# A change to a kernel

A Trainium2 kernel in raw Bass for eight cores. Each change is traced through the code before it is run; then its result is given, and at the end why.

## The inputs

From the reference program:

~~~python
D_MODEL = 1024
BATCH = 8
SEQ = 8192
DEPTH = 1
N_META = 16
BLOCK = 128
PAD = BLOCK - N_META
HG_HEADS = 4
HG_K = 128
HG_V = 128
HG_KW = HG_HEADS * HG_K
HG_VW = HG_HEADS * HG_V
SUB = 16
ATT_HEADS = 8
ATT_KV_HEADS = 2
HEAD_DIM = 64
ATT_QW = ATT_HEADS * HEAD_DIM
ATT_KVW = ATT_KV_HEADS * HEAD_DIM
WINDOW = 128
ROPE_THETA = 10000.0
N_BRANCH = 2
D_FF = ((-(-8 * D_MODEL // 3) + 255) // 256) * 256
EPS = 1e-5
ALPHA = (2.0 * DEPTH) ** 0.25
BETA = (8.0 * DEPTH) ** -0.25
SPLIT_SIZES = (HG_KW, HG_KW, HG_VW, HG_VW, ATT_QW, ATT_KVW, ATT_KVW, N_BRANCH * D_MODEL)
IN_W = sum(SPLIT_SIZES)
kernel_name = "hgrn2_swa_sink_hybrid_deepnorm"
def setup_inputs(seed: int = 0) -> dict:
    key = jax.random.key(seed)
    ks = jax.random.split(key, 18)
    f32 = jnp.float32
    nrm = lambda k, shape, s: jax.random.normal(k, shape, f32) * s
    return {
        "x": nrm(ks[0], (BATCH, SEQ, D_MODEL), 1.0),
        "meta_tokens": nrm(ks[1], (N_META, D_MODEL), 1.0),
        "ln_emb_g": 1.0 + nrm(ks[2], (D_MODEL,), 0.02),
        "ln_emb_b": nrm(ks[3], (D_MODEL,), 0.02),
        "w_in": nrm(ks[4], (DEPTH, D_MODEL, IN_W), D_MODEL ** -0.5),
        "hg_lower_bounds": nrm(ks[5], (DEPTH + 1, HG_KW), 0.1),
        "hg_norm_g": 1.0 + nrm(ks[6], (DEPTH, HG_V), 0.02),
        "attn_sinks": nrm(ks[7], (DEPTH, ATT_HEADS), 0.5),
        "w_branch_hg": nrm(ks[8], (DEPTH, HG_VW, D_MODEL), HG_VW ** -0.5),
        "w_branch_attn": nrm(ks[9], (DEPTH, ATT_QW, D_MODEL), ATT_QW ** -0.5),
        "w_out": nrm(ks[10], (DEPTH, D_MODEL, D_MODEL), BETA * D_MODEL ** -0.5),
        "ln1_g": 1.0 + nrm(ks[11], (DEPTH, D_MODEL), 0.02),
        "ln1_b": nrm(ks[12], (DEPTH, D_MODEL), 0.02),
        "w_ffn_in": nrm(ks[13], (DEPTH, D_MODEL, 2 * D_FF), D_MODEL ** -0.5),
        "w_ffn_out": nrm(ks[14], (DEPTH, D_FF, D_MODEL), BETA * D_FF ** -0.5),
        "ln2_g": 1.0 + nrm(ks[15], (DEPTH, D_MODEL), 0.02),
        "ln2_b": nrm(ks[16], (DEPTH, D_MODEL), 0.02),
    }
~~~

## The kernel

This version passes the check below. Parts that the changes do not touch are left out, as marked.

~~~python
import math
from contextlib import ExitStack
import numpy as np
import concourse.bass as bass
import concourse.mybir as mybir
from concourse.bass_utils import run_bass_kernel_spmd
F32 = mybir.dt.float32
BF16 = mybir.dt.bfloat16
AF = mybir.ActivationFunctionType
ALU = mybir.AluOpType
AX = mybir.AxisListType
D = 1024
SEQ = 8192
NTILES = SEQ // 128 + 1
N_META = 16
PAD = 112
IN_W = 4864
WA = 2816
D_FF = 2816
NJ = D_FF // 128
EPS = 1e-5
ALPHA = 2.0 ** 0.25
NCORES = 8
DMA_SCRATCH = 4096
BASE = 4224
TOP = 229344
class Buf:
    __slots__ = ("name", "w", "r", "lo", "hi", "phase", "met")
    def __init__(self, name, lo=0, hi=0, phase=0):
        self.name = name
        self.w = None
        self.r = []
        self.lo = lo
        self.hi = hi
        self.phase = phase
        self.met = False
class Bank(Buf):
    __slots__ = ("i", "left")
    def __init__(self):
        Buf.__init__(self, "bank")
        self.i = None
        self.left = 0
class Op:
    __slots__ = ("eng", "fn", "deps", "idx", "milestone", "semval", "dma", "dmacount", "reads", "writes",
                 "cost", "part", "left", "after", "ready", "banks", "kb", "tab", "port")
    def __init__(self, eng, fn, dma, reads, writes):
        self.eng = eng
        self.fn = fn
        self.deps = {}
        self.milestone = False
        self.semval = None
        self.dma = dma
        self.dmacount = None
        self.reads = list(reads)
        self.writes = list(writes)
COST = {"pe": 1.73, "act": 0.6, "dve": 0.69, "pool": 0.8, "sp": 0.33}
HOP = 0.15
LAND = 2.0
RATE = {"sp": 250.0, "pool": 190.0}
RING = 2
SPARE = 2
TABLES = ("et", "el", "st")
SWITCH = 1.28
def arrange(ops, slots):
    bufs = {}
    for n, o in enumerate(ops):
        o.idx = n
        o.deps = {}
# ... lines 69 to 84 left out
        o.deps.pop(id(o), None)
        o.left = len(o.deps)
        o.after = []
        o.ready = 0.0
        o.banks = []
        for b in list(o.reads) + list(o.writes):
            if isinstance(b, Bank) and b not in o.banks:
                o.banks.append(b)
                b.left += 1
# ... lines 94 to 96 left out
    for o in ops:
        if o.banks:
            parts[o.part] = parts.get(o.part, 0) + 1
    free = [0.0] * 8
    held = [False] * 8
# ... lines 102 to 109 left out
    out = []
    while len(out) < len(ops):
        oldest = min(parts) if parts else 0
        pick = None
        for e in Sched.ENGS:
            for o in ready[e]:
                at = max(clock[e], o.ready)
                if o.port:
                    at = max(at, port)
                if o.dma is not None and e == "pool":
                    at = max(at, landed[e][-RING])
                need = sum(1 for b in o.banks if b.i is None)
                if need:
                    idle = sorted(free[i] for i in range(8) if not held[i])
                    if len(idle) < need + (0 if o.part == oldest else SPARE):
                        continue
                    at = max(at, idle[need - 1])
                if o.tab is not None and o.tab not in table:
                    at += SWITCH
                key = (at, 0, o.idx)
# ... lines 130 to 134 left out
        for b in o.banks:
            if b.i is None:
                b.i = min((i for i in range(8) if not held[i]), key=lambda i: free[i])
                held[b.i] = True
        if o.tab is not None and o.tab not in table:
            table = [k for k in TABLES if o.tab in k][-1 if o.tab == "e" and table == "st" else 0]
        end = at + o.cost
        clock[e] = end
# ... lines 143 to 159 left out
        if o.banks:
            parts[o.part] -= 1
            if not parts[o.part]:
                del parts[o.part]
    for b in bufs.values():
        b.w = None
# ... lines 166 to 168 left out
        o.reads = [slots[b.i] if isinstance(b, Bank) else b for b in o.reads]
        o.writes = [slots[b.i] if isinstance(b, Bank) else b for b in o.writes]
    return out
class Sched:
    ENGS = ("pe", "act", "dve", "pool", "sp")
    def __init__(self):
        self.ops = []
        self.part = 0
        self.placed = []
        self.dma_counts = {}
    def op(self, eng, fn, reads=(), writes=(), dma=None, cost=None, kb=256, tab=None, port=None):
        o = Op(eng, fn, dma, reads, writes)
        o.kb = kb
        o.tab = tab
        o.port = (eng == "pool" and dma is None) if port is None else port
        o.cost = COST[eng] if cost is None else cost
        o.part = self.part
        for b in list(o.reads) + list(o.writes):
            if b.hi and not b.met:
                b.met = True
                for old in self.placed:
                    if old.phase < b.phase and old.met and old.lo < b.hi and b.lo < old.hi:
                        if old not in o.writes:
                            o.writes.append(old)
        self.ops.append(o)
        return o
    def resolve(self):
        self.dma_counts = {}
        for o in self.ops:
# ... lines 198 to 202 left out
            for b in writes:
                if b.w is not None and id(b.w) not in o.deps:
                    o.deps[id(b.w)] = (b.w, "WAW")
                for r in b.r:
# ... lines 207 to 218 left out
    def _needed(o, d, kind):
        return d.dma is not None or d.eng != o.eng or kind == "RAW" or o.eng != "pe"
    def finalize(self):
# ... lines 222 to 257 left out
        for o in self.ops:
            if o.dma is None and o.milestone:
                cnt[o.eng] += 1
                o.semval = cnt[o.eng]
    def emit(self, nc, block, sems, dma_sems):
        engobj = {"pe": "tensor", "act": "scalar", "dve": "vector", "pool": "gpsimd", "sp": "sync"}
        for eng in self.ENGS:
            myops = [o for o in self.ops if o.eng == eng]
            if not myops:
                continue
            def body(e, myops=myops, eng=eng):
                for o in myops:
                    for d in o.deps:
                        if d.dma is not None:
                            e.wait_ge(dma_sems[d.dma], 16 * d.dmacount)
                        else:
                            e.wait_ge(sems[d.eng], d.semval)
                    inst = o.fn(e)
                    if o.dma is not None:
                        inst.then_inc(dma_sems[o.dma], 16)
                    elif o.milestone:
                        inst.then_inc(sems[eng], 1)
            getattr(block, engobj[eng])(body)
class Region:
    def __init__(self, nc, S, lo, hi, phase):
        self.nc, self.S, self.at, self.hi, self.phase = nc, S, lo, hi, phase
    def one(self, name, shape, dt):
        n = (4 if dt == F32 else 2)
        for s in shape[1:]:
            n *= s
        n = -(-n // 32) * 32
        assert self.at + n <= self.hi, (name, self.at + n - self.hi)
        t = self.nc.alloc_sbuf_tensor_at(name, list(shape), dt, offset=self.at)
        self.lo = self.at
        self.at += n
        return t, self.buf(name)
    def buf(self, name):
        b = Buf(name, self.lo, self.at, self.phase)
        self.S.placed.append(b)
        return b
    def many(self, name, shape, dt, n):
        got = [self.one("%s_%d" % (name, i), shape, dt) for i in range(n)]
        return [t for t, _ in got], [b for _, b in got]
def flat(t):
    return t[:].rearrange("p a b -> p (a b)")
def build(NT=NTILES):
    nc = bass.Bass("TRN2", target_bir_lowering=False, dynamic_dma_scratch_size=DMA_SCRATCH)
    NOUT = (NT - 1) * 128
    def din(name, shape, dt=F32):
        return nc.dram_tensor(name, list(shape), dt, kind="ExternalInput").ap()
# ... lines 308 to 324 left out
    ln2_b = din("ln2_b", [1, D])
    rope_t = din("rope_t", [NTILES * 128, 128])
    cmat = din("cmat", [128, 640])
    out = nc.dram_tensor("y_out", [NOUT, D], F32, kind="ExternalOutput").ap()
    h_d = nc.dram_tensor("h_scr", [NTILES * 128, D], F32, kind="Internal").ap()
    hT_d = nc.dram_tensor("hT_scr", [NTILES, 128, 2048], BF16, kind="Internal").ap()
    oa_d = nc.dram_tensor("oa_scr", [NTILES * 128, D], BF16, kind="Internal").ap()
    h1_d = nc.dram_tensor("h1_scr", [NTILES * 128, D], F32, kind="Internal").ap()
    h1b_d = nc.dram_tensor("h1b_scr", [NTILES * 128, D], BF16, kind="Internal").ap()
    es = ExitStack()
    with es:
        sems = {e: es.enter_context(nc.semaphore("s_" + e)) for e in Sched.ENGS}
        ps = es.enter_context(nc.psum_tensor("ps", [128, 8, 512], F32))
        block = es.enter_context(nc.Block())
        SLOTS = [Buf("bank%d" % i) for i in range(8)]
        S = Sched()
        def psb(b):
            return ps[:, b.i, :]
        def psb16(b):
            return ps[:, b.i, :].bitcast(BF16)
        K = 1024
        R_MID = (BASE, BASE + 64 * K)
        R_A = (BASE + 64 * K, TOP)
        R_B = (BASE + 64 * K, BASE + 147 * K)
        R_F = (BASE + 147 * K, TOP)
        RM = Region(nc, S, BASE, BASE + 64 * K, 0)
# ... lines 351 to 357 left out
        RA = Region(nc, S, R_A[0], R_A[1], 0)
        WBLK = [(512, 512), (1024, 512), (2560, 256), (0, 512), (1536, 512), (2048, 512)]
# ... lines 360 to 364 left out
        hbf, Bhbf = RA.many("hbf", [128, D], BF16, 2)
        hT, BhT = [], []
        for i in range(2):
            t_, b_ = RA.one("hT_%d" % i, [128, 8, 256], BF16)
            hT.append(t_)
            BhT.append([b_, RA.buf("hT_%d_1" % i)])
        rt, Brt = RA.many("rt", [128, 128], F32, 3)
        Gemb, BG = RA.one("Gemb", [128, D], F32)
        Bemb, BB = RA.one("Bemb", [128, D], F32)
# ... lines 374 to 377 left out
        E, BE_ = RA.many("E", [128, 512], F32, 2)
# ... lines 379 to 381 left out
        dec, Bdec = RA.many("dec", [128, 8, 2], F32, 3)
        v_bf, Bv = RA.many("v_bf", [128, 512], BF16, 4)
        A_sb, BA_sb = RA.many("A_sb", [128, 4, 128], BF16, 2)
        gn, Bgn = RA.many("gn", [128, 512], F32, 2)
        sq, Bsq = RA.one("sq", [128, 4, 128], F32)
        T, BT = RA.one("T", [128, 4, 128], F32)
        Sbf, BSbf = RA.many("Sbf", [128, 4, 128], BF16, 2)
        t1, Bt1 = RA.one("t1", [128, 512], F32)
        t2, Bt2 = RA.one("t2", [128, 512], F32)
        oa, Boa = [], []
        for i in range(2):
            t_, b_ = RA.one("oa_%d" % i, [128, D], BF16)
            oa.append(t_)
            Boa.append([b_, RA.buf("oa"), RA.buf("oa")])
        qkr, Bqkr = [], []
        for i in range(2):
            t_, b_ = RA.one("qkr_%d" % i, [128, 640], BF16)
            qkr.append(t_)
            Bqkr.append([b_, RA.buf("qkr")])
        qkT, BqkT = RA.many("qkT", [128, 5, 128], BF16, 3)
        vaug, Bvaug = RA.many("vaug", [128, 2, 65], BF16, 4)
        kTm, BkTm = RA.one("kTm", [128, 32], BF16)
        vm, Bvm = RA.one("vm", [128, 2, 65], BF16)
        Ec, BEc = RA.many("Ec", [128, 2, 512], BF16, 2)
        Ep, BEp = RA.many("Ep", [128, 2, 512], BF16, 2)
        Em, BEm = RA.many("Em", [128, 512], BF16, 2)
        tk1, Btk1 = RA.one("tk1", [128, 128], F32)
        tk2, Btk2 = RA.one("tk2", [128, 128], F32)
        smask, Bsm = RA.one("smask", [128, 512], BF16)
        mask, Bmask = RA.one("mask", [128, 128], BF16)
        Bc = Bmask
        small = {}
        def sm(name, n, k=1):
            got = RA.many(name, [128, n], F32, k)
            return got if k > 1 else (got[0][0], got[1][0])
        nb, Bnb = sm("nb", 8, 2)
        bp, Bbp = sm("bp", 8, 2)
        c2, Bc2 = sm("c2", 4)
        nc2, _ = sm("nc2", 4)
        oc2, _ = sm("oc2", 4)
        lc2, _ = sm("lc2", 4)
        lb, Blb = sm("lb", 8)
        esink, Bes = sm("esink", 8)
        cneg, Bcn = sm("cneg", 4)
        ss, Bss = sm("ss", 4, 2)
        rsn, Brsn = sm("rsn", 4, 2)
        den, Bden = sm("den", 8, 2)
        rden, Brden = sm("rden", 8, 2)
        Dm, BDm = sm("Dm", 4, 2)
        st6, Bst6 = sm("st6", 12, 2)
        mv, Bmv = sm("mv", 2, 2)
        ve, Bve = sm("ve", 1, 2)
        rs, Brs = sm("rs", 1, 2)
        def bc(dst, src):
            return lambda e: e.dma_start(out=dst, in_=src.partition_broadcast(128))
        xs_ = x32[2]
        w_av = {}
        at = 0
        for c0, n in WBLK:
            w_av[c0] = w_a[:, at:at + 8 * n]
            at += 8 * n
        def load_win(c0):
            t = win[c0]
            S.op("pool", lambda e: e.dma_start(out=t[:].rearrange("p a b -> p (a b)"), in_=w_av[c0]),
                 reads=[BB], writes=[Bwin[c0]], dma="wa%d" % c0, cost=0.6, kb=4 * n)
        def load_tile(t):
            i = t % 3
            xb = x32[i]
            if t == 0:
                S.op("pool", lambda e: e.memset(xb[:], 0.0), writes=[Bx32[i]])
                S.op("sp", lambda e: e.dma_start(out=xb[PAD:128, :], in_=meta), reads=[Bx32[i]], writes=[Bx32[i]],
                     dma="x%d" % i, kb=64)
            else:
                S.op("sp", lambda e: e.dma_start(out=xb[:], in_=x[(t - 1) * 128:t * 128, :]), writes=[Bx32[i]],
                     dma="x%d" % i, kb=512)
            S.op("sp", lambda e: e.dma_start(out=rt[i][:], in_=rope_t[t * 128:(t + 1) * 128, :]), writes=[Brt[i]],
                 dma="rt%d" % i, kb=64)
        load_tile(0)
        S.op("sp", lambda e: e.dma_start(out=xs_[:, 0:640], in_=cmat), writes=[Bx32[2]], dma="c0", kb=384)
        S.op("sp", lambda e: e.dma_start(out=lb[:], in_=hg_lb), writes=[Blb], dma="c1", kb=8)
        S.op("sp", bc(Gemb[:], ln_emb_g), writes=[BG], dma="c3", kb=512)
        S.op("sp", bc(Bemb[:], ln_emb_b), writes=[BB], dma="c4", kb=512)
        S.op("sp", bc(esink[:], sinks), writes=[Bes], dma="c2", kb=8)
        for c0, n in WBLK[:3]:
            load_win(c0)
        S.op("dve", lambda e: e.tensor_copy(out=mask[:], in_=xs_[:, 0:128]), reads=[Bx32[2]], writes=[Bc])
        S.op("dve", lambda e: e.tensor_copy(out=smask[:], in_=xs_[:, 128:640]), reads=[Bx32[2]], writes=[Bsm])
        S.op("dve", lambda e: e.memset(cneg[:], -0.5), writes=[Bcn])
        S.op("dve", lambda e: e.tensor_tensor(out=c2[:], in0=lb[:, 0:4], in1=lb[:, 4:8], op=ALU.subtract),
             reads=[Blb], writes=[Bc2])
        S.op("act", lambda e: e.activation(out=c2[:], in_=c2[:], func=AF.Tanh, scale=0.5), reads=[Bc2], writes=[Bc2], tab="t")
        S.op("dve", lambda e: e.tensor_scalar(out=c2[:], in0=c2[:], scalar1=-0.25, scalar2=0.25, op0=ALU.mult,
                                              op1=ALU.add), reads=[Bc2], writes=[Bc2])
        S.op("dve", lambda e: e.tensor_scalar(out=nc2[:], in0=c2[:], scalar1=-1.0, scalar2=None, op0=ALU.mult),
             reads=[Bc2], writes=[Bc2])
        S.op("dve", lambda e: e.tensor_scalar(out=oc2[:], in0=c2[:], scalar1=-1.0, scalar2=1.0, op0=ALU.mult,
                                              op1=ALU.add), reads=[Bc2], writes=[Bc2])
        S.op("act", lambda e: e.activation(out=lc2[:], in_=c2[:], func=AF.Ln), reads=[Bc2], writes=[Bc2], cost=0.2, tab="l")
        S.op("act", lambda e: e.activation(out=esink[:], in_=esink[:], func=AF.Exp), reads=[Bes], writes=[Bes], tab="e")
        S.op("pool", lambda e: e.memset(T[:], 0.0), writes=[BT])
        for i in range(2):
            S.op("dve", (lambda e, i=i: e.memset(Em[i][:], 0.0)), writes=[BEm[i]])
        for i in range(4):
            S.op("dve", (lambda e, i=i: e.memset(vaug[i][:], 1.0)), writes=[Bvaug[i]])
        S.op("dve", lambda e: e.memset(dec[2][:], 1.0), writes=[Bdec[2]])
        S.op("dve", lambda e: e.memset(kTm[:], 0.0), writes=[BkTm])
        S.op("dve", lambda e: e.memset(zt[:], 0.0), writes=[Bzt])
        S.op("dve", lambda e: e.memset(vm[:], 0.0), writes=[Bvm])
        def turn(dst, src, reads, writes, name, kb):
            S.op("sp", lambda e: e.dma_start_transpose(out=dst, in_=src), reads=reads, writes=writes, dma=name, kb=kb)
        def layer_norm(k, b, Bb, G, BGt, Bt, BBt, eps, cn, Bcnt, sets):
            st, Bst, m, Bm, v_, Bv_, r, Br = sets
            def f(e):
                e.bn_stats(out=st[:, 0:6], in_=b[:, 0:512])
                return e.bn_stats(out=st[:, 6:12], in_=b[:, 512:1024])
            S.op("dve", f, reads=[Bb], writes=[Bst], cost=1.4)
            S.op("dve", lambda e: e.bn_aggr(out=m[:], in_=st[:]), reads=[Bst], writes=[Bm], cost=0.2)
            S.op("pool", lambda e: e.tensor_scalar(out=v_[:], in0=m[:, 1:2], scalar1=eps, scalar2=None, op0=ALU.add),
                 reads=[Bm], writes=[Bv_], cost=0.25)
            S.op("pool", lambda e: e.tensor_tensor(out=r[:], in0=v_[:], in1=cn, op=ALU.pow), reads=[Bv_, Bcnt],
                 writes=[Br], cost=0.58)
            S.op("dve", lambda e: e.scalar_tensor_tensor(out=b[:], in0=b[:], scalar=m[:, 0:1], in1=G[:],
                                                         op0=ALU.subtract, op1=ALU.mult),
                 reads=[Bb, Bm, BGt], writes=[Bb], cost=1.28, port=True)
            S.op("dve", lambda e: e.scalar_tensor_tensor(out=b[:], in0=b[:], scalar=r[:, 0:1], in1=Bt[:],
                                                         op0=ALU.mult, op1=ALU.add),
                 reads=[Bb, Br, BBt], writes=[Bb], cost=1.28, port=True)
        Bhd = [Buf("hd%d" % t) for t in range(NT)]
        BhTd = [Buf("hTd%d" % t) for t in range(NT)]
        BoTd = [Buf("oTd%d" % t) for t in range(NT)]
        Bh1d = [Buf("h1d%d" % t) for t in range(NT)]
        Bh1Td = [Buf("h1Td%d" % t) for t in range(NT)]
        def norm_tile(t, hb, slot):
            i, i2 = t % 3, t % 2
            xb = x32[i]
            layer_norm(i2, xb, Bx32[i], Gemb, BG, Bemb, BB, EPS, cneg[:, 0:1], Bcn,
                       (st6[i2], Bst6[i2], mv[i2], Bmv[i2], ve[i2], Bve[i2], rs[i2], Brs[i2]))
            if t > 0:
                S.op("sp", lambda e: e.dma_start(out=h_d[t * 128:(t + 1) * 128, :], in_=xb[:]), reads=[Bx32[i]],
                     writes=[Bhd[t]], dma="hs%d" % i, kb=512)
            S.op("act", lambda e: e.copy(out=hbf[i2][:], in_=xb[:]), reads=[Bx32[i]], writes=[Bhbf[i2]], cost=1.06)
            turn(hT[hb][:, :, slot * 128:(slot + 1) * 128], hbf[i2][:], [Bhbf[i2]], [BhT[hb][slot]],
                 "hT%d" % i2, 400)
        def head_proj(hb, nt, c0, hp, bk):
            n = nt * 128
            def f(e):
                inst = None
                for j in range(2):
                    col = (2 * hp + j) * 128
                    for c in range(8):
                        inst = e.matmul(psb(bk)[:, j * n:(j + 1) * n], win[c0][:, c, col:col + 128],
                                        hT[hb][:, c, 0:n], start=(c == 0), stop=(c == 7))
                return inst
            S.op("pe", f, reads=BhT[hb][0:nt] + [Bwin[c0]], writes=[bk], cost=0.95 * nt)
        def tok_proj(hb, slot, c0, n, bk):
            def f(e):
                inst = None
                for c in range(8):
                    inst = e.matmul(psb(bk)[:, 0:n], hT[hb][:, c, slot * 128:(slot + 1) * 128], win[c0][:, c, 0:n],
                                    start=(c == 0), stop=(c == 7))
                return inst
            S.op("pe", f, reads=[BhT[hb][slot], Bwin[c0]], writes=[bk], cost=1.73 * n / 512)
        def rec_prep(p, tiles):
            nt = len(tiles)
            hb = p % 2
            n2 = 2 * nt * 128
            g4 = 4 * nt
            d3 = p % 3
            for hp in range(2):
                bk = Bank()
                head_proj(hb, nt, 512, hp, bk)
                S.op("act", (lambda e, bk=bk, hp=hp: e.activation(
                    out=thf[hb][:, hp * n2:(hp + 1) * n2], in_=psb(bk)[:, 0:n2], func=AF.Tanh, scale=-0.5)),
                     reads=[bk], writes=[Bthf[hb]], tab="t")
            if p == 0:
                v4 = thf[hb][:, 0:2 * n2].rearrange("p (h t) -> p h t", h=4)
                S.op("dve", lambda e: e.memset(v4[:, :, 0:PAD], -1.0), reads=[Bthf[hb]], writes=[Bthf[hb]])
            n = nt * 128
            g2 = 2 * nt
            def three(a):
                return a.rearrange("p (g s) -> p g s", s=128)
            bE = [Bank(), Bank()]
            for hp in range(2):
# ... lines 565 to 567 left out
                def ln_fn(e, hp=hp, bk=bk):
                    inst = None
                    for j in range(2):
                        hh = 2 * hp + j
                        inst = e.activation(out=psb(bk)[:, j * n:(j + 1) * n], in_=thf[hb][:, hh * n:(hh + 1) * n],
                                            func=AF.Ln, scale=nc2[:, hh:hh + 1], bias=oc2[:, hh:hh + 1])
                    return inst
# ... lines 575 to 582 left out
                S.op("dve", (lambda e, gs=gs, mid=mid, hp=hp: e.tensor_tensor(
                    out=bp[hb][:, gs].rearrange("p (h t) -> p h t", t=nt),
                    in0=mid.rearrange("p (h t) a -> p h (t a)", t=nt),
                    in1=lc2[:, 2 * hp:2 * hp + 2].unsqueeze(2).to_broadcast([128, 2, nt]), op=ALU.add)),
                     reads=[Blnf[hp], Bc2], writes=[Bbp[hb]], cost=0.1)
                def e_fn(e, hp=hp):
                    inst = None
                    for g in range(g2):
                        a = slice(g * 128, (g + 1) * 128)
                        inst = e.activation(out=E[hp][:, a], in_=lnf[:, hp * n2 + g * 128:hp * n2 + (g + 1) * 128],
                                            func=AF.Exp, bias=nb[hb][:, hp * g2 + g:hp * g2 + g + 1])
                    return inst
                S.op("act", e_fn, reads=[Blnf[hp], Bnb[hb]], writes=[BE_[hp]], cost=0.32 * g2, tab="e")
                def en_fn(e, hp=hp):
                    inst = None
                    for g in range(g2):
                        a = slice(g * 128, (g + 1) * 128)
                        inst = e.activation(out=psb(bE[hp])[:, a],
                                            in_=lnf[:, hp * n2 + g * 128:hp * n2 + (g + 1) * 128],
                                            func=AF.Exp, scale=-1.0, bias=bp[hb][:, hp * g2 + g:hp * g2 + g + 1])
                    return inst
# ... lines 604 to 609 left out
                S.op("dve", (lambda e, hp=hp, gs=gs: e.scalar_tensor_tensor(
                    out=kx[hb][:, gs, :], in0=three(thf[hb][:, hp * n2:(hp + 1) * n2]), scalar=1.0,
                    in1=three(psb(bE[hp])[:, 0:n2]), op0=ALU.add, op1=ALU.mult)),
                     reads=[Bthf[hb], bE[hp]], writes=[Bkx[hb]])
            turn(kxT[hb][:, 0:g4, :], flat(kx[hb])[:, 0:g4 * 128], [Bkx[hb]], [BkxT[hb]], "kxT%d" % hb, 400)
            if p == 0:
                return
            for hp in range(2):
                gs = slice(hp * g2, (hp + 1) * g2)
                bk = Bank()
                head_proj(hb, nt, 0, hp, bk)
                S.op("act", (lambda e, bk=bk: e.activation(out=psb(bk)[:, 0:n2], in_=psb(bk)[:, 0:n2],
                                                           func=AF.Silu)), reads=[bk], writes=[bk], tab="s")
                S.op("dve", (lambda e, bk=bk, hp=hp, gs=gs: e.tensor_tensor(
                    out=qs[hb][:, gs, :], in0=three(psb(bk)[:, 0:n2]), in1=three(E[hp][:, 0:n2]), op=ALU.mult)),
                     reads=[bk, BE_[hp]], writes=[Bqs[hb]])
        def value_proj(p, t, slot):
            bk = Bank()
            tok_proj(p % 2, slot, 1024, 512, bk)
            S.op("act", lambda e: e.copy(out=v_bf[t % 4][:], in_=psb(bk)), reads=[bk], writes=[Bv[t % 4]])
        def gate_proj(p, t, slot):
            bk = Bank()
            i2 = t % 2
            tok_proj(p % 2, slot, 1536, 512, bk)
            S.op("act", lambda e: e.activation(out=gn[i2][:], in_=psb(bk), func=AF.Silu), reads=[bk],
                 writes=[Bgn[i2]], tab="s")
        def rope(t, bk, nh, dst, Bdst, u1, Bu1, u2, Bu2):
            r = rt[t % 3]
            def src():
                return psb(bk)[:, 0:nh * 64].rearrange("p (h d) -> p h d", d=64)
            u1v = u1[:, 0:nh * 64].rearrange("p (h d) -> p h d", d=64)
            def ordered(u):
                return u[:].rearrange("p (a j d) -> p a j d", a=2, j=4) if nh == 8 else u[:, 0:128]
            S.op("dve", lambda e: e.tensor_tensor(out=u1v, in0=src(),
                                                  in1=r[:, 0:64].unsqueeze(1).to_broadcast([128, nh, 64]),
                                                  op=ALU.mult),
                 reads=[bk, Brt[t % 3]], writes=[Bu1], cost=0.16 + 0.067 * nh)
            S.op("dve", lambda e: e.tensor_tensor(
                out=u2[:, 0:nh * 64].rearrange("p (h a d) -> p h a d", a=2, d=32),
                in0=psb(bk)[:, 0:nh * 64].rearrange("p (h a d) -> p h a d", a=2, d=32)[:, :, ::-1, :],
                in1=r[:, 64:128].rearrange("p (a d) -> p a d", a=2).unsqueeze(1).to_broadcast([128, nh, 2, 32]),
                op=ALU.mult),
                 reads=[bk, Brt[t % 3]], writes=[Bu2], cost=0.16 + 0.067 * nh)
            S.op("pool", lambda e: e.tensor_tensor(out=dst, in0=ordered(u1), in1=ordered(u2), op=ALU.add),
                 reads=[Bu1, Bu2], writes=[Bdst], cost=0.2 + 0.12 * nh)
        def keys(p, t, slot):
            i4 = t % 4
            bk = Bank()
            tok_proj(p % 2, slot, 2560, 256, bk)
            i2, i3 = t % 2, t % 3
            rope(t, bk, 2, qkr[i2][:, 512:640], Bqkr[i2][1], tk1, Btk1, tk2, Btk2)
            S.op("act", lambda e: e.copy(out=vaug[i4][:, :, 0:64],
                                         in_=psb(bk)[:, 128:256].rearrange("p (g d) -> p g d", d=64)),
                 reads=[bk], writes=[bk, Bvaug[i4]], cost=0.28)
            if t == 0:
                turn(qkT[0][:, 4:5, :], qkr[0][:, 512:640], [Bqkr[0][1]], [BqkT[0]], "qkT0", 100)
                S.op("dve", lambda e: e.tensor_copy(out=kTm[:, 0:16], in_=qkT[0][:, 4, PAD:128]), reads=[BqkT[0]],
                     writes=[BkTm])
                for g in range(2):
                    S.op("sp", (lambda e, g=g: e.dma_start(out=vm[32 * g:32 * g + 16, g, :],
                                                           in_=vaug[0][PAD:128, g, :])),
                         reads=[Bvaug[0], Bvm], writes=[Bvm], dma="vm%d" % g, kb=8)
        def queries(p, t, slot):
            bk = Bank()
            tok_proj(p % 2, slot, 2048, 512, bk)
            i2, i3 = t % 2, t % 3
            rope(t, bk, 8, qkr[i2][:, 0:512].rearrange("p (j a d) -> p a j d", a=2, d=64), Bqkr[i2][0],
                 t1, Bt1, t2, Bt2)
            turn(qkT[i3][:], qkr[i2][:], Bqkr[i2], [BqkT[i3]], "qkT%d" % i3, 300)
        def recur(p, t, slot, nt):
            hb, i2, i4 = p % 2, t % 2, t % 4
            vb = v_bf[i4]
            def gi(hh):
                return hh * nt + slot
            dn = dec[p % 3][:, 0:4 * nt, :].rearrange("p (h t) c -> p h t c", t=nt)[:, :, slot, :]
            if slot == 0:
                np_ = 1 if p <= 1 else 2
                pv = dec[(p - 1) % 3][:, 0:4 * np_, :].rearrange("p (h t) c -> p h t c", t=np_)[:, :, np_ - 1, :]
            else:
                pv = dec[p % 3][:, 0:4 * nt, :].rearrange("p (h t) c -> p h t c", t=nt)[:, :, slot - 1, :]
            S.op("pool", lambda e: e.tensor_tensor(out=Dm[i2][:].unsqueeze(2), in0=dn[:, :, 0:1], in1=pv[:, :, 1:2],
                                                   op=ALU.mult),
# ... lines 692 to 699 left out
                def a_fn(e):
                    inst = None
                    for hh in range(4):
                        kh, qh, c = kx[hb][:, gi(hh), :], qs[hb][:, gi(hh), :], hh * 128
                        e.matmul(psb(bA)[0:64, c:c + 64], kh[:, 0:64], qh[:, 0:64], start=True, stop=True)
                        e.matmul(psb(bA)[64:128, c:c + 64], zt[:], qh[:, 0:64], start=True, stop=True)
                        inst = e.matmul(psb(bA)[:, c + 64:c + 128], kh, qh[:, 64:128], start=True, stop=True)
                    return inst
# ... lines 708 to 713 left out
                def o1_fn(e):
                    inst = None
                    for hh in range(4):
                        inst = e.matmul(psb(bO)[:, hh * 128:(hh + 1) * 128], A_sb[i2][:, hh, :],
                                        vb[:, hh * 128:(hh + 1) * 128], start=(hh == 0), stop=False,
                                        skip_group_check=True)
                    return inst
                S.op("pe", o1_fn, reads=[BA_sb[i2], Bv[i4]], writes=[bO], cost=0.23)
                def o2_fn(e):
                    inst = None
                    for hh in range(4):
                        inst = e.matmul(psb(bO)[:, hh * 128:(hh + 1) * 128], qs[hb][:, gi(hh), :],
                                        Sbf[i2][:, hh, :], start=False, stop=(hh == 3), skip_group_check=True)
                    return inst
                S.op("pe", o2_fn, reads=[Bqs[hb], BSbf[i2]], writes=[bO], cost=0.23)
            bP = Bank()
            def p_fn(e):
                inst = None
                for hh in range(4):
                    inst = e.matmul(psb(bP)[:, hh * 128:(hh + 1) * 128], kxT[hb][:, gi(hh), :],
                                    vb[:, hh * 128:(hh + 1) * 128], start=True, stop=True)
                return inst
            S.op("pe", p_fn, reads=[BkxT[hb], Bv[i4]], writes=[bP], cost=0.23)
            S.op("dve", lambda e: e.tensor_tensor(out=flat(T), in0=flat(T), in1=psb(bP), op=ALU.add),
                 reads=[BT, bP], writes=[BT])
            if t == 0:
                return
            S.op("act", lambda e: e.activation(out=flat(sq), in_=psb(bO), func=AF.Square), reads=[bO],
                 writes=[bO, Bsq])
            S.op("dve", lambda e: e.tensor_tensor(out=gn[i2][:], in0=psb(bO), in1=gn[i2][:], op=ALU.mult),
# ... lines 744 to 751 left out
            S.op("pool", lambda e: e.tensor_tensor(out=oa[i2][:, 0:512].rearrange("p (h v) -> p h v", h=4),
# ... lines 753 to 755 left out
                 cost=1.05)
        def attend(t):
            i2, i4, p4 = t % 2, t % 4, (t - 1) % 4
            i3, p3 = t % 3, (t - 1) % 3
            qT2 = flat(qkT[i3])[:, 0:512]
            def scores(kk, Bk, Et, BEt, which):
                b0, b1 = Bank(), Bank()
                def f(e):
                    e.matmul(psb(b0), kk[0:64, :], qT2[0:64, :], start=True, stop=True)
                    return e.matmul(psb(b1), kk[64:128, :], qT2[64:128, :], start=True, stop=True)
                S.op("pe", f, reads=[Bk, BqkT[i3]], writes=[b0, b1], cost=0.33)
                for g, b in ((0, b0), (1, b1)):
                    S.op("act", (lambda e, g=g, b=b: e.activation(out=Et[:, g, :], in_=psb(b), func=AF.Exp,
                                                                  scale=0.125)), reads=[b], writes=[BEt], tab="e")
                Ev = Et[:].rearrange("p g (j q) -> p (g j) q", q=128)
                pat, base, mul = ([[0, 8], [1, 128]], 0, -1) if which == "cur" else ([[0, 8], [-1, 128]], -1, 1)
                S.op("pool", lambda e: e.affine_select(out=Ev, in_=Ev, pattern=pat, compare_op=ALU.is_ge, fill=0.0,
                                                       base=base, channel_multiplier=mul),
                     reads=[BEt], writes=[BEt], cost=1.1)
            has_prev = t >= 2
            if has_prev:
                scores(qkT[p3][:, 4, :], BqkT[p3], Ep[i2], BEp[i2], "prev")
            scores(qkT[i3][:, 4, :], BqkT[i3], Ec[i2], BEc[i2], "cur")
            bm = Bank()
            def m_fn(e):
                e.matmul(psb(bm)[0:32, :], kTm[0:64, :], qT2[0:64, :], start=True, stop=True)
                return e.matmul(psb(bm)[32:64, :], kTm[64:128, :], qT2[64:128, :], start=True, stop=True)
            S.op("pe", m_fn, reads=[BkTm, BqkT[i3]], writes=[bm], cost=0.33)
            S.op("act", lambda e: e.activation(out=Em[i2][0:64, :], in_=psb(bm)[0:64, :], func=AF.Exp, scale=0.125),
                 reads=[bm], writes=[BEm[i2]], tab="e")
            bo = [Bank(), Bank()]
            def pv_fn(e):
                inst = None
                for h8 in range(8):
                    g, j = h8 // 4, h8 % 4
                    o_ap = psb(bo[g])[:, j * 65:(j + 1) * 65]
                    js = slice(j * 128, (j + 1) * 128)
                    e.matmul(o_ap, Ec[i2][:, g, js], vaug[i4][:, g, :], start=True, stop=False)
                    if has_prev:
                        e.matmul(o_ap, Ep[i2][:, g, js], vaug[p4][:, g, :], start=False, stop=False)
                    inst = e.matmul(o_ap, Em[i2][:, js], vm[:, g, :], start=False, stop=True)
                return inst
            S.op("pe", pv_fn, reads=[BEc[i2], BEm[i2], Bvaug[i4], Bvm] + ([BEp[i2], Bvaug[p4]] if has_prev else []),
                 writes=bo, cost=0.8)
            for g in range(2):
                def ov(g=g):
                    return psb(bo[g])[:, 0:260].rearrange("p (j d) -> p j d", d=65)
                S.op("dve", (lambda e, ov=ov, g=g: e.tensor_tensor(
                    out=den[i2][:, 4 * g:4 * g + 4].unsqueeze(2), in0=ov()[:, :, 64:65],
                    in1=esink[:, 4 * g:4 * g + 4].unsqueeze(2), op=ALU.add)),
                     reads=[bo[g], Bes], writes=[Bden[i2]], cost=0.16)
            S.op("dve", lambda e: e.reciprocal(out=rden[i2][:], in_=den[i2][:]), reads=[Bden[i2]],
                 writes=[Brden[i2]], cost=0.2)
            for g in range(2):
                def ov(g=g):
                    return psb(bo[g])[:, 0:260].rearrange("p (j d) -> p j d", d=65)
                S.op("dve", (lambda e, ov=ov, g=g: e.tensor_tensor(
                    out=oa[i2][:, 512 + 256 * g:768 + 256 * g].rearrange("p (j d) -> p j d", d=64), in0=ov()[:, :, 0:64],
                    in1=rden[i2][:, 4 * g:4 * g + 4].unsqueeze(2).to_broadcast([128, 4, 64]), op=ALU.mult)),
                     reads=[bo[g], Brden[i2]], writes=[Boa[i2][1 + g]], cost=0.43)
        def branch_out(t):
            i2 = t % 2
            S.op("sp", lambda e: e.dma_start(out=oa_d[t * 128:(t + 1) * 128, :], in_=oa[i2][:]), reads=Boa[i2],
                 writes=[BoTd[t]], dma="oas%d" % i2)
        def mid_weights(k):
            gate = [Bhd[2 * k + 1]]
            if k < 8:
                S.op("pool", lambda e: e.dma_start(out=wg[k][:].rearrange("p a b c -> p (a b c)"), in_=w_g[k]),
                     reads=gate, writes=[Bwg[k]], dma="wg%d" % k, cost=0.6, kb=1024)
            else:
                t_, b_, src = ((wbh, Bwbh, w_bhg), (wba, Bwba, w_batt), (wo, Bwo, w_out))[k - 8]
                S.op("pool", lambda e: e.dma_start(out=flat(t_), in_=src), reads=gate, writes=[b_],
                     dma="wm%d" % k, cost=0.6, kb=4096 if t_ is wo else 2048)
        pairs = [[0]] + [[t, t + 1] for t in range(1, NT, 2)]
        loaded = [0]
        def prefetch(p):
            if p < len(pairs):
                for t in pairs[p]:
                    if t > loaded[0]:
                        load_tile(t)
                        loaded[0] = t
        prefetch(1)
        for c0, n in WBLK[3:]:
            load_win(c0)
        for p, tiles in enumerate(pairs):
            nt = len(tiles)
            S.part = 4 * p
            prefetch(p)
            for s, t in enumerate(tiles):
                norm_tile(t, p % 2, s)
            if p > 0:
                S.op("sp", (lambda e, p=p: e.dma_start(out=hT_d[p], in_=flat(hT[p % 2]))), reads=BhT[p % 2],
                     writes=[BhTd[p]], dma="hTs%d" % (p % 2), kb=512)
            S.part = 4 * p + 1
            rec_prep(p, tiles)
            for s, t in enumerate(tiles):
                S.part = 4 * p + 2 + s
                value_proj(p, t, s)
                keys(p, t, s)
                if t > 0:
                    queries(p, t, s)
                    gate_proj(p, t, s)
                recur(p, t, s, nt)
                if t > 0:
                    attend(t)
                    branch_out(t)
            if 4 <= p < 15:
                mid_weights(p - 4)
        RB = Region(nc, S, R_B[0], R_B[1], 1)
        hTg, BhTg = [], []
        oTg, BoTg = [], []
        for i in range(2):
            t_, b_ = RB.one("hTg_%d" % i, [128, 2, 8, 256], BF16)
            hTg.append(t_)
            BhTg.append([b_, RB.buf("hTg")])
            t_, b_ = RB.one("oTg_%d" % i, [128, 8, 512], BF16)
            oTg.append(t_)
            BoTg.append([b_])
        G1, BG1 = RB.one("G1", [128, D], F32)
        B1, BB1 = RB.one("B1", [128, D], F32)
        ng, Bng = RB.one("ng", [128, 1], F32)
        cnb, Bcnb = RB.one("cnb", [128, 1], F32)
        th, Bth = RB.many("th", [128, 512], BF16, 4)
        m1, Bm1 = RB.many("m1", [128, 512], BF16, 2)
        rr, Brr = RB.many("rr", [128, 512], F32, 2)
        mT, BmT = RB.many("mT", [128, 8, 512], BF16, 2)
        hin, Bhin = RB.many("hin", [128, D], F32, 3)
        h1b, Bh1b = RB.many("h1b", [128, D], BF16, 2)
        sets1 = []
        for i in range(2):
            a = RB.one("st6b_%d" % i, [128, 12], F32)
            b = RB.one("mvb_%d" % i, [128, 2], F32)
            c = RB.one("veb_%d" % i, [128, 1], F32)
            d = RB.one("rsb_%d" % i, [128, 1], F32)
            sets1.append(a + b + c + d)
        P0 = 4 * len(pairs) + 4
        S.part = P0
        tiles2 = list(range(1, NT))
        groups = [tiles2[i:i + 4] for i in range(0, len(tiles2), 4)]
        def load_mid(g):
            gi = g % 2
            for k in range(2):
                S.op("sp", (lambda e, k=k: e.dma_start(out=hTg[gi][:, k, :, :].rearrange("p c q -> p (c q)"),
                                                       in_=hT_d[2 * g + 1 + k])),
                     reads=[BhTd[2 * g + 1 + k]], writes=[BhTg[gi][k]], dma="hTg%d_%d" % (gi, k), kb=512)
            t0 = groups[g][0] * 128
            S.op("sp", lambda e: e.dma_start_transpose(out=oTg[gi][:], in_=oa_d[t0:t0 + 512, :]),
                 reads=[BoTd[t] for t in groups[g]], writes=BoTg[gi], dma="oTg%d" % gi, kb=1800)
        def load_hin(t):
            i = t % 3
            S.op("sp", lambda e: e.dma_start(out=hin[i][:], in_=h_d[t * 128:(t + 1) * 128, :]), reads=[Bhd[t]],
                 writes=[Bhin[i]], dma="hin%d" % i, kb=512)
        S.op("sp", bc(G1[:], ln1_g), writes=[BG1], dma="c5", kb=512)
        S.op("sp", bc(B1[:], ln1_b), writes=[BB1], dma="c6", kb=512)
        S.op("sp", lambda e: e.dma_start(out=ng[:], in_=hg_ng), writes=[Bng], dma="c7", kb=8)
        load_mid(0)
        S.op("dve", lambda e: e.memset(cnb[:], -0.5), writes=[Bcnb])
        S.op("dve", lambda e: e.tensor_scalar(out=flat(wbh), in0=flat(wbh), scalar1=ng[:, 0:1], scalar2=None,
                                              op0=ALU.mult), reads=[Bwbh, Bng], writes=[Bwbh],
             cost=2.3)
        RF = Region(nc, S, R_F[0], R_F[1], 1)
        wfi, Bwfi, wfo, Bwfo = [], [], [], []
        NEARLY = 18
        for j in range(NEARLY):
            t_, b_ = RF.one("wfi%d" % j, [128, 2, 8, 128], BF16)
            wfi.append(t_)
            Bwfi.append(b_)
        def load_wfi(j, behind):
            S.op("pool", lambda e: e.dma_start(out=wfi[j][:].rearrange("p a b c -> p (a b c)"), in_=w_fi[j]),
                 reads=behind, writes=[Bwfi[j]], dma="wf%d" % j, cost=0.6, kb=1024)
        def merge_group(g):
            gi = g % 2
            def gate(d, k, tb, Btb):
                bk = Bank()
                def f(e):
                    inst = None
                    for c in range(8):
                        inst = e.matmul(psb(bk), wg[d][:, k, c, :], hTg[gi][:, :, c, :], start=(c == 0),
                                        stop=(c == 7))
                    return inst
                S.op("pe", f, reads=BhTg[gi] + [Bwg[d]], writes=[bk])
                S.op("act", lambda e: e.activation(out=tb[:], in_=psb(bk), func=AF.Tanh, scale=0.5), reads=[bk],
                     writes=[Btb], tab="t")
            def branch(d, w, Bw, c0, bk):
                def f(e):
                    inst = None
                    for c in range(4):
                        inst = e.matmul(psb(bk), w[:, c, d * 128:(d + 1) * 128], oTg[gi][:, c0 + c, :],
                                        start=(c == 0), stop=(c == 3))
                    return inst
                S.op("pe", f, reads=BoTg[gi] + [Bw], writes=[bk], cost=0.87)
# ... lines 947 to 963 left out
        def out_tile(g, k, t):
# ... lines 965 to 967 left out
            def f(e):
                inst = None
                for n in range(2):
                    for c in range(8):
                        inst = e.matmul(psb(pp[n]), mT[gi][:, c, k * 128:(k + 1) * 128],
                                        wo[:, c, n * 512:(n + 1) * 512], start=(c == 0), stop=(c == 7))
                return inst
# ... lines 975 to 980 left out
            layer_norm(0, r, Bhin[i], G1, BG1, B1, BB1, EPS / (ALPHA * ALPHA), cnb[:, 0:1], Bcnb, sets1[i2])
            S.op("sp", lambda e: e.dma_start(out=h1_d[t * 128:(t + 1) * 128, :], in_=r[:]), reads=[Bhin[i]],
                 writes=[Bh1d[t]], dma="h1o%d" % i, kb=512)
            S.op("act", lambda e: e.copy(out=h1b[i2][:], in_=r[:]), reads=[Bhin[i]], writes=[Bh1b[i2]], cost=1.06)
            S.op("sp", lambda e: e.dma_start(out=h1b_d[t * 128:(t + 1) * 128, :], in_=h1b[i2][:]), reads=[Bh1b[i2]],
                 writes=[Bh1Td[t]], dma="h1bo%d" % i2)
        for g in range(len(groups)):
            S.part = P0 + 2 * g
            if g + 1 < len(groups):
                load_mid(g + 1)
            merge_group(g)
            S.part = P0 + 2 * g + 1
            for k, t in enumerate(groups[g]):
                load_hin(t)
                out_tile(g, k, t)
                at = 4 * g + k - 6
                if at >= 0 and at % 3 == 0 and at // 3 < NEARLY:
                    load_wfi(at // 3, [Bh1d[t - 1]])
        P1 = P0 + 2 * len(groups)
        S.part = P1
        RW = Region(nc, S, R_MID[0], R_MID[1], 2)
        for j in range(NEARLY, NJ):
# ... lines 1003 to 1009 left out
        RC = Region(nc, S, R_B[0], R_B[1], 2)
# ... lines 1011 to 1025 left out
        def load_group(g):
            gi = g % 2
            t0 = groups[g][0] * 128
            S.op("sp", lambda e: e.dma_start_transpose(out=hTf[gi][:], in_=h1b_d[t0:t0 + 512, :]),
                 reads=[Bh1Td[t] for t in groups[g]], writes=[BhTf[gi]], dma="hTf%d" % gi, kb=1800)
        def load_h1(t):
            i = t % 3
            S.op("sp", lambda e: e.dma_start(out=h1in[i][:], in_=h1_d[t * 128:(t + 1) * 128, :]), reads=[Bh1d[t]],
                 writes=[Bh1in[i]], dma="h1in%d" % i, kb=512)
        def ffn_in(g, j):
# ... lines 1036 to 1038 left out
                def f(e, k=k, bk=bk):
                    inst = None
                    for c in range(8):
                        inst = e.matmul(psb(bk), wfi[j][:, k, c, :], hTf[gi][:, c, :], start=(c == 0),
                                        stop=(c == 7))
                    return inst
# ... lines 1045 to 1052 left out
        def ffn_out(t, k):
# ... lines 1054 to 1057 left out
                def f(e, n=n):
                    inst = None
                    for j in range(NJ):
                        inst = e.matmul(psb(pp[n]), gT[j][:, k * 128:(k + 1) * 128],
                                        wfo[j][:, n * 512:(n + 1) * 512], start=(j == 0), stop=(j == NJ - 1))
                    return inst
# ... lines 1064 to 1068 left out
            layer_norm(0, r, Bh1in[i], G2, BG2, B2, BB2, EPS / (ALPHA * ALPHA), cn2[:, 0:1], Bcn2, sets2[i2])
            S.op("sp", lambda e: e.dma_start(out=out[(t - 1) * 128:t * 128, :], in_=r[:]), reads=[Bh1in[i]],
                 dma="out%d" % i, kb=512)
        load_group(0)
        for j in range(NEARLY, NJ):
            load_wfi(j, [])
        for j in range(NJ):
            S.op("pool", (lambda e, j=j: e.dma_start(out=wfo[j][:], in_=w_fo[j])), writes=[Bwfo[j]],
                 dma="wo%d" % j, cost=0.6, kb=512)
        S.op("sp", bc(G2[:], ln2_g), writes=[BG2], dma="c8", kb=512)
        S.op("sp", bc(B2[:], ln2_b), writes=[BB2], dma="c9", kb=512)
        S.op("dve", lambda e: e.memset(cn2[:], -0.5), writes=[Bcn2])
        for g in range(len(groups)):
            S.part = P1 + 2 * g
            if g + 1 < len(groups):
                load_group(g + 1)
            for j in range(NJ):
                ffn_in(g, j)
            S.part = P1 + 2 * g + 1
            for k, t in enumerate(groups[g]):
                load_h1(t)
                ffn_out(t, k)
        S.ops = arrange(S.ops, SLOTS)
        S.finalize()
        dsems = {k: es.enter_context(nc.semaphore("d_" + k)) for k in S.dma_counts}
        S.emit(nc, block, sems, dsems)
        def sp_end(e):
            for k, v in S.dma_counts.items():
                e.wait_ge(dsems[k], 16 * v)
        block.sync(sp_end)
    return nc
def _const_tables():
# ... lines 1101 to 1105 left out
    sin = np.sin(ang).astype(np.float32)
    rope_t = np.concatenate([cos, cos, -sin, sin], axis=1).astype(np.float32)
    s = np.arange(128)
    upper = (s[:, None] <= s[None, :]).astype(np.float32)
    steps = np.broadcast_to((np.arange(512) % 128 != 0).astype(np.float32)[None, :], (128, 512))
    cmat = np.ascontiguousarray(np.concatenate([upper, steps], axis=1).astype(np.float32))
    return rope_t, cmat
def _in_maps(inputs, cores):
    rope_t, cmat = _const_tables()
    f = lambda a: np.ascontiguousarray(np.asarray(a, dtype=np.float32))
    def rows(w):
        return w.reshape(-1, 128, w.shape[-1]).transpose(1, 0, 2)
# ... lines 1118 to 1124 left out
    shared = {
# ... lines 1126 to 1141 left out
        "ln2_b": f(inputs["ln2_b"]).reshape(1, D),
        "rope_t": rope_t,
        "cmat": cmat,
    }
    xs = np.asarray(inputs["x"], dtype=np.float32)
    return [dict(shared, x=np.ascontiguousarray(xs[b])) for b in cores]
def kernel(**inputs):
    nc = build(NTILES)
    in_maps = _in_maps(inputs, list(range(NCORES)))
    res = run_bass_kernel_spmd(nc, in_maps, core_ids=list(range(NCORES)))
    return np.stack([np.asarray(r["y_out"], dtype=np.float32) for r in res.results], axis=0)
~~~

## The check

Each version is built for the chip and then run in the instruction-level simulator with its race detector on. The run must end, and the outputs must be finite and agree with the reference within bounds. A version can fail by a data race, a semaphore race, a deadlock, NaN or inf, wrong values, a read of memory that it has not written, or a refusal by the build. The simulator fills memory that was never written with NaN and refuses most reads of bytes that still belong to an earlier tile.

## Change 1, to the kernel above

~~~diff
--- before.py
+++ after.py
@@ -454,9 +454,14 @@
             else:
                 S.op("sp", lambda e: e.dma_start(out=xb[:], in_=x[(t - 1) * 128:t * 128, :]), writes=[Bx32[i]],
                      dma="x%d" % i, kb=512)
-            S.op("sp", lambda e: e.dma_start(out=rt[i][:], in_=rope_t[t * 128:(t + 1) * 128, :]), writes=[Brt[i]],
-                 dma="rt%d" % i, kb=64)
+        def load_rope(t):
+            i = t % 3
+            if t < NT:
+                S.op("sp", lambda e: e.dma_start(out=rt[i][:], in_=rope_t[t * 128:(t + 1) * 128, :]),
+                     writes=[Brt[i]], dma="rt%d" % i, kb=64)
         load_tile(0)
+        load_rope(0)
+        load_rope(1)
         S.op("sp", lambda e: e.dma_start(out=xs_[:, 0:640], in_=cmat), writes=[Bx32[2]], dma="c0", kb=384)
         S.op("sp", lambda e: e.dma_start(out=lb[:], in_=hg_lb), writes=[Blb], dma="c1", kb=8)
         S.op("sp", bc(Gemb[:], ln_emb_g), writes=[BG], dma="c3", kb=512)
@@ -837,28 +842,36 @@
         prefetch(1)
         for c0, n in WBLK[3:]:
             load_win(c0)
+        def norm_pair(p):
+            if p < len(pairs):
+                for s, t in enumerate(pairs[p]):
+                    norm_tile(t, p % 2, s)
+                if p > 0:
+                    S.op("sp", (lambda e, p=p: e.dma_start(out=hT_d[p], in_=flat(hT[p % 2]))), reads=BhT[p % 2],
+                         writes=[BhTd[p]], dma="hTs%d" % (p % 2), kb=512)
+                prefetch(p + 1)
+        def tile(p, t, s, nt):
+            value_proj(p, t, s)
+            keys(p, t, s)
+            if t > 0:
+                queries(p, t, s)
+                gate_proj(p, t, s)
+            recur(p, t, s, nt)
+            if t > 0:
+                attend(t)
+                branch_out(t)
+            load_rope(t + 2)
+        norm_pair(0)
+        rec_prep(0, pairs[0])
         for p, tiles in enumerate(pairs):
-            nt = len(tiles)
-            S.part = 4 * p
-            prefetch(p)
             for s, t in enumerate(tiles):
-                norm_tile(t, p % 2, s)
-            if p > 0:
-                S.op("sp", (lambda e, p=p: e.dma_start(out=hT_d[p], in_=flat(hT[p % 2]))), reads=BhT[p % 2],
-                     writes=[BhTd[p]], dma="hTs%d" % (p % 2), kb=512)
-            S.part = 4 * p + 1
-            rec_prep(p, tiles)
-            for s, t in enumerate(tiles):
-                S.part = 4 * p + 2 + s
-                value_proj(p, t, s)
-                keys(p, t, s)
-                if t > 0:
-                    queries(p, t, s)
-                    gate_proj(p, t, s)
-                recur(p, t, s, nt)
-                if t > 0:
-                    attend(t)
-                    branch_out(t)
+                S.part = 4 * p + s
+                if s == min(1, len(tiles) - 1):
+                    norm_pair(p + 1)
+                tile(p, t, s, len(tiles))
+                if s == min(0, len(tiles) - 1) and p + 1 < len(pairs):
+                    S.part = 4 * p + s + 1
+                    rec_prep(p + 1, pairs[p + 1])
             if 4 <= p < 15:
                 mid_weights(p - 4)
         RB = Region(nc, S, R_B[0], R_B[1], 1)
~~~

### Trace

1. The diff, hunk by hunk.
 - Hunk 1 takes the `rt[i]` load out of `load_tile` and puts it in `load_rope(t)`, which is skipped for `t >= NT`. It touches `rt`, `Brt` and the semaphores `d_rt0` to `d_rt2`. `load_rope(0)` and `load_rope(1)` now follow `load_tile(0)`.
 - Hunk 2a adds `norm_pair(p)`: `norm_tile` on each tile of the pair, the `hT_d[p]` store, then `prefetch(p + 1)`. It touches `x32`, `hbf`, `hT`, `hT_d`.
 - Hunk 2b adds `tile(p, t, s, nt)`, the old per-tile body, with `load_rope(t + 2)` at its end.
 - Hunk 2c issues `norm_pair(0)` and `rec_prep(0, pairs[0])` before the loop.
 - Hunk 2d rewrites the pair loop: `norm_pair(p + 1)` when `s == min(1, len(tiles) - 1)`, and `rec_prep(p + 1, ...)` when `s == min(0, len(tiles) - 1)`. `S.part` becomes `4 * p + s`, or `4 * p + s + 1` for `rec_prep`. It touches `hT`, `thf`, `kx`, `qs`, `E`, `dec` and the banks.

2. Rope tables. Is `rt[t % 3]` written with tile t before `rope` reads it? Tiles 0 and 1 are loaded into `rt[0]` and `rt[1]` at the start. Tile 0 ends with `load_rope(2)` into `rt[2]`, and tile 1 ends with `load_rope(3)` into `rt[0]`, whose reader, tile 0's `keys`, was issued earlier. In the middle, tile 30 issues `load_rope(32)` into `rt[2]`, last read by tile 29. At the end, tile 63 asks for 65, which `if t < NT` rejects for NT = 65. The readers list `Brt[t % 3]`, and the load stands before the read in program order in every case.

3. Input tiles. Does `prefetch` overwrite an `x32` slot too early? `load_tile(0)` fills `x32[0]`; the older `prefetch(1)` fills `x32[1]` and `x32[2]`. The latter comes after the mask copies that read `xs_`, which is `x32[2]`. `norm_pair(0)` then calls `prefetch(1)`, where `t > loaded[0]` is false because `loaded[0]` is 2. `norm_pair(1)` normalizes tiles 1 and 2 and then loads tiles 3 and 4 into slots 0 and 1. Slot 0's last user was tile 0's norm, and slot 1's was tile 1's norm just before. `Bx32` names every one of those accesses, so the order holds.

4. Pair 0 and the first loop trip. `norm_pair(0)` writes `hT[0][:, :, 0:128]` only, since `pairs[0]` is `[0]` and `slot` is 0. `rec_prep(0, [0])` has `nt = 1` and reads `hT[hb][:, c, 0:n]` with n = 128, so only the written half. In the loop at p = 0, `tiles` is `[0]`, and `min(1, 0)` and `min(0, 0)` are both 0. Thus `norm_pair(1)` comes first and writes `hT[1]` columns 0:256, then `tile(0, 0, 0, 1)`, then `rec_prep(1, [1, 2])` reading `hT[1]`. That trip is consistent.

5. The trip p = 1, `tiles = [1, 2]`, `len(tiles) - 1 = 1`.
 - s = 0: `s == min(1, 1)` is false, so no norm is issued. `tile(1, 1, 0, 2)` runs. Then `s == min(0, 1)` is true and `rec_prep(2, [3, 4])` is issued.
 - s = 1: `s == min(1, 1)` is true, so `norm_pair(2)` is issued now, followed by `tile(1, 2, 1, 2)`.
 The two conditions put `rec_prep(2)` ahead of `norm_pair(2)`. Does anything else fill `hT[0]` for pair 2 by then? The only printed writer of `hT` is the `turn(hT[hb][:, :, slot * 128:(slot + 1) * 128], ...)` in `norm_tile`, and `norm_tile` is now called only from `norm_pair`. No call with p = 2 precedes.

6. What that early `rec_prep(2)` reads. `hb = p % 2 = 0`, `nt = 2`, and `head_proj(hb, nt, 512, hp, bk)` streams `hT[hb][:, c, 0:n]` with n = 256 for c = 0..7. Columns 0:128 hold tile 0 from pair 0. Columns 128:256 of `hT[0]` belong to slot 1, and pair 0 had no slot 1. The setup memsets cover `x32[0]`, `T`, `Em`, `vaug`, `dec[2]`, `kTm`, `zt`, `vm` and `cneg`, but not `hT`. So the matmul reads half of its moving operand from SBUF never written.

7. Could the scheduler repair the order? `arrange` is partly left out, but it numbers operations in the order given (`o.idx = n`). The read at `rec_prep(2)` lists `BhT[0][0]` and `BhT[0][1]`, and the later transpose that writes them is recorded as a write after that read. A dependency drawn from program order therefore makes the transpose wait for the stale read. No race arises here; the read is firmly before the write.

8. How far the bad data goes. The matmul result passes through `AF.Tanh` into `thf[0]`, then through the partly printed `rec_prep` into `kx[0]` and `kxT[0]`. In `recur` for tile 4, `p_fn` multiplies `kxT[hb][:, gi(hh), :]` with v, and `flat(T)` adds the product to the running state. If no check stopped it, NaN from the unwritten columns would therefore persist in `T` and reach the outputs. Had the bytes been finite, pairs from 2 onward would still use the hidden states of pair p − 2 for the gates and the recurrent queries, while `value_proj` and `keys` use the right pair.

9. Later trips. At p = 2, tiles [3, 4], `rec_prep(3)` reads `hT[1]` before `norm_pair(3)`, so it finds tiles 1 and 2: stale but written. The unwritten half is met only once, at p = 1, and the stale use repeats up to the last pair. At the last p = 32 both calls are guarded by `len(pairs)`.

10. The `dec` ring. Does `rec_prep(p + 1)`, issued before tile 2 of pair p, overwrite live decay values? `rec_prep(2)` writes `dec[2]`; the second tile of pair 1 reads `dec[1]`. The initial ones in `dec[2]` were read at p = 0 as `(p - 1) % 3 = 2`, earlier. Three slots suffice: p, p + 1 and, for slot 0, p − 1, whose reader was issued before.

11. Parts and banks. At p = 1, `rec_prep(2)` and the second tile share part 5, where before they had separate numbers. Could `arrange` then run out of banks and find no pick? The printed rule `need + (0 if o.part == oldest else SPARE)` gives the oldest part all idle banks. Parts of `arrange` and `rec_prep` are left out, so a build stop is not excluded, but no printed line shows one.

12. Legality. The moved operations keep their engines, shapes and memories, no SBUF allocation is added, and no PSUM operand is new.

13. Ranking. The certain fault is that `rec_prep(2)` precedes `norm_pair(2)`, and its first consequence on every schedule is the matmul's read of `hT[0]` columns 128:256, which nothing has written. Wrong values, and NaN further on if no check stopped it, would follow from that same fault. The forecast is failure by a read of never-written memory; a report of it as NaN is the closest alternative.

Verdict before the run: it reads memory that it has not written, or goes out of bounds (chance of passing: 2 in 100).

### Result

The version read memory that it had not written, or went out of bounds.

~~~text
RuntimeError: Attempt to read data for sbuf tensor hT_0_66 (id: 28) accessed memory that's partially uninitialized
~~~

## Trying a fix

Steps 5 and 6 found this fault. The message's `hT_0_66` is `hT[0]`, partially uninitialized because only columns 0:128 were written when `rec_prep(2)` streams 0:256. The repair must issue `norm_pair(p + 1)` before `rec_prep(p + 1)` in every trip, keeping that `rec_prep` ahead of the pair's second tile.

~~~diff
--- before.py
+++ after.py
@@ -867,5 +867,5 @@
             for s, t in enumerate(tiles):
                 S.part = 4 * p + s
-                if s == min(1, len(tiles) - 1):
+                if s == 0:
                     norm_pair(p + 1)
                 tile(p, t, s, len(tiles))
~~~

At `s == 0` the norm now fills both slots of `hT[(p + 1) % 2]`, whose readers belong to pair p - 1 and were issued earlier, and `rec_prep(p + 1)` follows. Input slots, the `dec` ring and the parity buffers keep program-order dependencies. The remaining risk is the part number shared by `rec_prep` and the second tile, or a left-out buffer without enough copies. Both risks weigh little. Chance of passing: 90 in 100.

The patched version passed the check.

The pass confirms that the order of `norm_pair(p + 1)` and `rec_prep(p + 1)` was the fault; the patched version was not run on a chip. The patch cures it and adds no wait beyond what the data needs. It gives up the placing of `norm_pair(p + 1)` beside the second tile of a pair: it now stands before the first. `rec_prep(p + 1)` keeps its early place. No other printed place shows the slip.

## Why change 1 failed

The deciding rule comes from the code: `rec_prep(p)` must follow the `norm_pair(p)` that fills its `hT` slot. Before the change one trip of the loop ran `norm_tile` on every tile of the pair and then `rec_prep(p, tiles)`, neither of them under a condition.

The refusal comes from the message. A chip would be harmed too (not run): by the code, pair 2 would take its recurrent gates and queries from tile 0 and leftover bytes, and pairs from 3 on from pair p − 2, on top of whatever pair 2 left in `T`.

The trace in hindsight. The forecast was right. Step 5 decided it by running p = 1 for both values of s, and step 6 found the unwritten half. Step 8 is inexact on one point: pair 2 would take the hidden states of pair p − 2 for tile 3 alone, since pair 0 has no second tile, and tile 4 would take leftover bytes.

Step 7 rests on the partly left-out `arrange`, as it says, and step 11 on parts of `arrange` and `rec_prep`. Step 10 takes the `dec` write of `rec_prep` from left-out lines, with only `d3 = p % 3` printed. The patched version keeps the same `rt` loads and `dec` ring, so its pass settles the doubts of steps 2 and 10 for the simulator alone; the build stop of step 11 was ruled out when the version of change 1 reached the simulator. The spread of NaN in step 8 was not run.

To carry over. When a loop is rewritten so that a producer and its consumer for the next pair sit under separate conditions, evaluate both conditions for each loop length, here one and two tiles, and check that the producer is issued first. Check too how much of a rotating buffer its first, shorter use wrote.
